# A change to a kernel

A Trainium2 kernel in raw Bass. Each change is traced through the code before it is run; then its result is given, and at the end why.

## The inputs

From the reference program:

~~~python
D_MODEL = 1024
BATCH = 1
SEQ = 128
DEPTH = 1
DEC_BATCH = 1
DEC_SEQ = 512
PAST_LEN = 256
GRID_W = 64
D_MIX = D_MODEL
D_LRU = D_MIX // 2
LRU_BLOCKS = 8
LRU_BW = D_LRU // LRU_BLOCKS
LRU_C = 8.0
CONV_W = 4
CONV_LEFT = 2
D_HGRN = D_MIX - D_LRU
HG_HEADS = 4
HG_DK = D_HGRN // HG_HEADS
HG_DV = D_HGRN // HG_HEADS
CHUNK = 16
N_EXPERTS = 16
EC_CAPACITY_FACTOR = 2
D_EXPERT = D_MODEL
N_MOD = 6
IN_SIZES = (D_LRU, D_LRU, D_HGRN, D_HGRN, D_HGRN, D_HGRN, D_HGRN)
D_IN = sum(IN_SIZES)
EPS = 1e-6
kernel_name = "hybrid_rglru_hgrn2_ec_moe_diffusion_step"
_drawn_inputs = setup_inputs
def setup_inputs(seed: int = 0) -> dict:
    key = jax.random.key(seed)
    ks = jax.random.split(key, 32)
    f32 = jnp.float32
    nrm = lambda k, shape, s: jax.random.normal(k, shape, f32) * s
    u = jax.random.uniform(ks[14], (DEPTH, 2, D_LRU), f32, minval=0.9, maxval=0.999)
    a0 = u ** (1.0 / LRU_C)
    return {
        "x_prompt": nrm(ks[0], (BATCH, SEQ, D_MODEL), 1.0),
        "x_sample": nrm(ks[1], (DEC_BATCH, DEC_SEQ, D_MODEL), 1.0),
        "state_lru": nrm(ks[2], (DEC_BATCH, DEPTH, 2, D_LRU), 0.5),
        "state_hgrn": nrm(ks[3], (DEC_BATCH, DEPTH, 2, HG_HEADS, HG_DK, HG_DV), 0.5),
        "c": nrm(ks[4], (DEC_BATCH, D_MODEL), 1.0),
        "c_ctx": nrm(ks[5], (D_MODEL,), 1.0),
        "w_ada": nrm(ks[6], (DEPTH, D_MODEL, N_MOD * D_MODEL), 0.5 * D_MODEL ** -0.5),
        "b_ada": nrm(ks[7], (DEPTH, N_MOD * D_MODEL), 0.01),
        "norm_mix": 1.0 + nrm(ks[8], (DEPTH, D_MODEL), 0.02),
        "w_in": nrm(ks[9], (DEPTH, D_MODEL, D_IN), D_MODEL ** -0.5),
        "conv_w": nrm(ks[10], (DEPTH, CONV_W, D_LRU), CONV_W ** -0.5),
        "conv_b": nrm(ks[11], (DEPTH, D_LRU), 0.01),
        "lru_wa": nrm(ks[12], (DEPTH, 2, LRU_BLOCKS, LRU_BW, LRU_BW), LRU_BW ** -0.5),
        "lru_ba": nrm(ks[13], (DEPTH, 2, D_LRU), 0.01),
        "lru_wx": nrm(ks[15], (DEPTH, 2, LRU_BLOCKS, LRU_BW, LRU_BW), LRU_BW ** -0.5),
        "lru_bx": nrm(ks[16], (DEPTH, 2, D_LRU), 0.01),
        "lru_lambda": jnp.log(a0) - jnp.log1p(-a0),
        "norm_lru": 1.0 + nrm(ks[17], (DEPTH, D_LRU), 0.02),
        "hgrn_gamma": nrm(ks[18], (2, DEPTH + 1, D_HGRN), 0.5),
        "norm_hgrn": 1.0 + nrm(ks[19], (DEPTH, HG_DV), 0.02),
        "w_out": nrm(ks[20], (DEPTH, D_MIX, D_MODEL), D_MIX ** -0.5),
        "norm_ffn": 1.0 + nrm(ks[21], (DEPTH, D_MODEL), 0.02),
        "w_router": nrm(ks[22], (DEPTH, D_MODEL, N_EXPERTS), D_MODEL ** -0.5),
        "w_gate": nrm(ks[23], (DEPTH, N_EXPERTS, D_MODEL, D_EXPERT), D_MODEL ** -0.5),
        "w_up": nrm(ks[24], (DEPTH, N_EXPERTS, D_MODEL, D_EXPERT), D_MODEL ** -0.5),
        "w_down": nrm(ks[25], (DEPTH, N_EXPERTS, D_EXPERT, D_MODEL), D_EXPERT ** -0.5),
        "norm_final": 1.0 + nrm(ks[26], (D_MODEL,), 0.02),
    }
def setup_inputs(seed=0):
    import zlib
    import numpy as np
    out = dict(_drawn_inputs(seed))
    spreads = {}
    factors = {'state_lru': 4.627,
     'state_hgrn': 8.0,
     'norm_mix': 3.513,
     'lru_ba': 8.0,
     'lru_bx': 8.0,
     'norm_lru': 8.0,
     'norm_hgrn': 8.0,
     'norm_ffn': 7.726,
     'norm_final': 2.785}
    for name, (base, spread) in spreads.items():
        noise = np.random.default_rng([zlib.crc32(name.encode()), seed]).standard_normal(out[name].shape)
        drawn = base * np.exp(spread * noise) if base else spread * noise
        out[name] = __import__('jax').numpy.asarray(drawn.astype(out[name].dtype))
    for name, factor in factors.items():
        out[name] = (out[name] * factor).astype(out[name].dtype)
    return out
~~~

## The kernel

This version passes the check below. Parts that the changes do not touch are left out, as marked.

~~~python
import numpy as np
import concourse.bass as bass
from concourse import mybir
from contextlib import ExitStack
F32 = mybir.dt.float32
I32 = mybir.dt.int32
U32 = mybir.dt.uint32
ALU = mybir.AluOpType
ACT = mybir.ActivationFunctionType
AX = mybir.AxisListType
P = 128
D = 1024
KT = D // P
TS, TP = 512, 128
T = TS + TP
NT = T // P
# ... lines 17 to 20 left out
HEADS = 4
DK = 128
NE = 16
# ... lines 24 to 27 left out
SLOTS = 6
LEAF = 16
LEVELS = (64, 32, 16)
NSC = 3
QSCALE = float(DK) ** -0.5
# ... lines 33 to 43 left out
IN_XR, IN_GR, IN_Q, IN_FF, IN_FB, IN_V, IN_OG = range(7)
# ... lines 45 to 47 left out
SLOT_OF, TURNS = {}, [0] * SLOTS
for _what, _slot in LOADS:
    SLOT_OF[_what] = (_slot, TURNS[_slot])
# ... lines 51 to 71 left out
FILL = []
# ... lines 73 to 76 left out
EARLY = FILL[1].pop(0)
USE = {item: n for n, item in enumerate(HEAD0 + [EARLY] + [item for fill in FILL for item in fill])}
N_USE = len(USE)
UNITS = 2 * HEADS
ADA_UNIT = {0: 4, 1: 6, 3: 8, 5: 10}
Y_ORDER = [4, 5, 6, 0, 1, 2, 3, 7]
def program(nc, x_prompt, x_sample, state_lru, state_hgrn, c, c_ctx, w_ada, b_ada, norm_mix, w_in,
# ... lines 84 to 90 left out
    with ctx:
# ... lines 92 to 94 left out
        def sem(name):
            return ctx.enter_context(nc.semaphore(name))
        ring = sb("ring", [P, SLOTS, KT, 512])
# ... lines 98 to 102 left out
        reg_e = sb("reg_e", [P, 2048])
        o_sum = sb("o_sum", [P, T])
        state_out = sb("state_out", [P, P])
        ident = sb("ident", [P, P])
        causal = sb("causal", [P, P], I32)
        ones = sb("ones", [P, P])
# ... lines 109 to 115 left out
        ffn_scale = sb("ffn_scale", [P, KT, 2])
        w_rs = sb("w_rs", [P, 2, KT, 32])
# ... lines 118 to 133 left out
        decay = sb("decay", [P, NT])
        stat = sb("stat", [P, 4, NT])
        w_rt = sb("w_rt", [P, KT, NE])
# ... lines 137 to 145 left out
        pa = [ps("pa0"), ps("pa1")]
        p45, p67 = ps("p45"), ps("p67")
        hT = reg_a[:, :].rearrange("p (k t) -> p k t", k=KT)
# ... lines 149 to 163 left out
        wbd = reg_e[:, :].rearrange("p (g d j e) -> p g d j e", g=2, d=2, j=LT)
        cum = reg_c[:, 0:T]
        lf = reg_c[:, T:2 * T]
        kk = reg_c[:, 2 * T:3 * T]
# ... lines 168 to 178 stand in the diff
        dump = [o_sum[:, 0:512], reg_e[:, 1280:1792]]
# ... lines 180 to 248 left out
        def score_at(n):
            if n < 2:
                return p45[:, 512 * n:512 * n + P]
            return p67[:, 640 + P * (n - 2):640 + P * (n - 1)]
# ... lines 253 to 259 left out
        s_par, s_wbd, s_consts = sem("params_loaded"), sem("gate_weights_loaded"), sem("consts_made")
        s_x = [sem(f"x_loaded{i}") for i in range(NT)]
        s_zero, zeroed = sem("gate_weights_zeroed"), sem("zeroed_by_vector")
# ... lines 263 to 271 left out
        act_step, dve_step, pool_step = sem("act_step"), sem("dve_step"), sem("pool_step")
# ... lines 273 to 282 left out
        ln_ps, ln_log, ln_rstd, lru_y, gr_y = sem("lru_norm_sums"), sem("lru_norm_log"), sem("lru_norm_rstd"), sem("lru_y_done"), sem("lru_y_gated")
# ... lines 284 to 294 stand in the diff
        hsq, hn_ps, hlog, hstd, hy = sem("head_squares"), sem("head_norm_sums"), sem("head_norm_log"), sem("head_norm_rstd"), sem("head_y_done")
        lst_ps, lst_done = sem("lru_state_turned"), sem("lru_state_row")
# ... lines 297 to 304 left out
        wrs_done, rb_ps, rb_done = sem("router_scaled"), sem("router_bias_sums"), sem("router_bias")
# ... lines 306 to 342 left out
        w_in_v = w_in[0].rearrange("(k p) n -> p k n", p=P)
# ... lines 344 to 353 stand in the diff
            for i in range(NT):
                src = x_sample[0, i * P:(i + 1) * P, :] if i < NT - 1 else x_prompt[0]
                sp_eng.dma_start(x_tok[:, i, :], src).then_inc(s_x[i], 16)
            def mixed(c):
                s = SLOT_OF[("ada", c)][0]
                for g in range(2):
                    sp_eng.dma_start(ring[:, s, :, 2 * P * g:2 * P * g + 2 * P], w_mix_v[:, :, g, c, :]).then_inc(loaded[s], 16)
            def first_columns(a, b, done):
                s = SLOT_OF[("in", IN_XR)][0]
                sp_eng.dma_start(ring[:, s, a:b, :], w_in_v[:, a:b, IN_XR * 512:(IN_XR + 1) * 512]).then_inc(done, 16)
# ... lines 364 to 380 left out
            def ring_load(i, m, kh, e):
                s, turn = PLACE[i][(m, kh, e)]
                sp_eng.wait_ge(freed[s], turn)
                sp_eng.dma_start(wide[:, s], expert_rows(i, m, kh, e)).then_inc(loaded[s], 16)
            def spare_row(what, k4, done):
                sp_eng.dma_start(spare_0[what][k4].unsqueeze(1), expert_rows(0, *what)[:, k4:k4 + 1, :]).then_inc(done, 16)
# ... lines 387 to 389 left out
            sp_eng.wait_ge(hy, HEADS)
            for k4 in range(4):
# ... lines 392 to 398 stand in the diff
                spare_row(("u", 1, 1), k4, loaded[SLOTS])
            sp_eng.wait_ge(spare_rows, 16 * 4)
            spare_row(("d", 0, 0), 0, spare_rows)
            sp_eng.wait_ge(g_s, 16)
            ring_load(0, "u", 0, 1)
            s, turn = PLACE[0][QUARTERS]
            sp_eng.wait_ge(freed[s], turn)
            for k4 in range(4):
                sp_eng.dma_start(wide[:, s, k4:k4 + 1], expert_rows(0, *QUARTERS)[:, k4:k4 + 1, :]).then_inc(loaded[s], 16)
            sp_eng.wait_ge(y_ps, 2 * NT)
            sp_eng.wait_ge(lg_ps, NT - 1)
            spare_row(("d", 0, 0), 1, spare_rows)
# ... lines 411 to 417 stand in the diff
            spare_row(("d", 0, 0), 3, spare_rows)
            sp_eng.wait_ge(lg_ps, NT)
            spare_row(("d", 0, 1), 1, spare_rows)
            sp_eng.wait_ge(slots_ps, 2)
# ... lines 422 to 425 left out
            def spare_load(i, m, kh, e):
                s, spent = PLACE[i][(m, kh, e)]
                if spent == len(SPARES[0]):
                    sp_eng.wait_ge(*uses(0, "u", 1, 1))
                else:
                    sp_eng.wait_ge(freed[s], spent - e)
# ... lines 432 to 447 left out
            for i in range(NT):
                sp_eng.dma_start(acc[:, i, :], sum_rows[i * P:(i + 1) * P, :]).then_inc(back, 16)
            for i in range(NT):
                sp_eng.wait_ge(f_y, i + 1)
                dst = y_sample[0, i * P:(i + 1) * P, :] if i < NT - 1 else y_prompt[0]
                sp_eng.dma_start(dst, acc[:, i, :]).then_inc(y_dma, 16)
            sp_eng.wait_ge(y_dma, NT * 16)
        @block.gpsimd
        def _(pool):
            nc.gpsimd.memset(eps[:, :], EPS).then_inc(s_consts, 1)
            nc.gpsimd.memset(ident[:, :], 0.0).then_inc(pool_step, 1)
            nc.gpsimd.memset(ones[:, :], 1.0).then_inc(s_consts, 1)
            pool.wait_ge(pool_step, 1)
            nc.gpsimd.affine_select(out=ident[:, :], in_=ident[:, :], compare_op=ALU.not_equal, fill=1.0, base=0,
                                    pattern=[[-1, P]], channel_multiplier=1).then_inc(s_consts, 1)
            nc.gpsimd.memset(causal[:, :], 1).then_inc(pool_step, 1)
# ... lines 464 to 469 stand in the diff
                if name not in AT_ONCE:
                    at = ROW0[name] - N_ONCE
                    pool.dma_start(lrow[at:at + r, :], flat(params[name]).rearrange("(r q) -> r q", q=P)).then_inc(s_late, 16)
            pool.wait_ge(loaded[SLOT_OF[("ada", 2)][0]], loaded_by(SLOT_OF[("ada", 2)][0], 0))
            for g, w in enumerate((lru_wa, lru_wx)):
# ... lines 475 to 479 left out
            pool.dma_start(w_rt[:, :, :], w_router[0].rearrange("(k p) n -> p k n", p=P)).then_inc(s_wbd, 16)
            pool.wait_ge(lst_done, 1)
# ... lines 482 to 484 left out
            nc.gpsimd.tensor_copy(hT_p[:, :, :], hT[:, :, TS:T]).then_inc(pool_step, 1)
            for u in range(2 * HEADS):
                h, d = u // 2, u % 2
# ... lines 488 to 494 stand in the diff
                    pool.dma_start(new_state_hgrn[0, 0, (u - 1) % 2, (u - 1) // 2], state_out[:, :]).then_inc(st_dma, 16)
                if u == UNITS - 1:
                    pool.wait_ge(rows_cp, 1)
# ... lines 498 to 504 stand in the diff
                                    pattern=[[1, P]], channel_multiplier=-1).then_inc(s_zero, 1)
# ... lines 506 to 512 left out
            def rows_out(i):
                pool.wait_ge(h_ready, i + 1)
                if i >= 2:
# ... lines 516 to 522 stand in the diff
            pool.wait_ge(empty[0], N_USE // 2 + 1)
            pool.wait_ge(gr_y, LT)
            nc.gpsimd.tensor_tensor(yT[:, 0:LT, TS:T], yT[:, 0:LT, TS:T], gate_p.rearrange("p (j t) -> p j t", j=LT),
                                    ALU.mult).then_inc(gr_y, 1)
            def gather_s(i):
                pool.indirect_dma_start(xg_s, None, h_rows[0:TS, :], bass.IndirectOffsetOnAxis(row_s[:, i:i + 1], 0)).then_inc(g_s, 16)
# ... lines 529 to 572 left out
            pool.wait_ge(st_dma, 16 * (1 + 2 * HEADS))
        @block.tensor
        def _(pe):
            def mm(out, lhsT, rhs, start=True, stop=True, **kw):
                return nc.tensor.matmul(out, lhsT, rhs, start=start, stop=stop, **kw)
            def wait_load(what):
                s, turn = SLOT_OF[what]
                pe.wait_ge(loaded[s], loaded_by(s, turn))
                return s
            def wait_pa(n):
                if n < 2:
# ... lines 584 to 594 stand in the diff
                    r.then_inc(full, 1)
            def project_prompt(item):
                g, j = item
# ... lines 598 to 605 stand in the diff
                    pe.sem_inc(freed[s], 1)
            def project(item):
                project_sample(item)
                project_prompt(item)
            def ada_sum(at):
                s = wait_load(("ada", at))
                if at == 0:
                    pe.wait_ge(zeroed, Z_ADA)
# ... lines 614 to 616 left out
                dst = ada_at(at, 0)
# ... lines 618 to 678 left out
            def lru_sum():
                pe.wait_ge(lsq_done, LT + 1)
                pe.wait_ge(gate_in, 4 * LT)
                mm(p45[:, 0:TS], ones[:, :], sq[0][:, 0:TS])
                mm(p45[:, TS:T], ones[:, :], sq[0][:, TS:T]).then_inc(ln_ps, 1)
                nc.tensor.transpose(p67[0:8, 0:P], lru_last[:, :, :].rearrange("p d j -> p (d j)"), ident[:, :]).then_inc(lst_ps, 1)
            def head_norm(h):
                pe.wait_ge(hsq, h + 1)
# ... lines 687 to 724 stand in the diff
                if u in ADA_UNIT:
                    pe.wait_ge(ada_add, ADA_UNIT[u] + 2)
                if u == 6:
                    pe.wait_ge(rows_cp, 1)
# ... lines 729 to 765 stand in the diff
                    r = mm(pa[0][:, j * P:(j + 1) * P], ring[:, s, k, j * P:(j + 1) * P], hT_p[:, k, :], k == 0, k == KT - 1)
# ... lines 767 to 863 left out
            for u in range(UNITS):
                fill = FILL[u]
# ... lines 866 to 875 left out
                elif u in ADA_UNIT:
                    pe.wait_ge(sc_done, NSC * u)
# ... lines 878 to 884 stand in the diff
                    nc.tensor.transpose(p45[0:64, 896:1024], row_cols[:, :, :, :].rearrange("p n g k -> p (n g k)"),
                                        ident[:, :]).then_inc(rows_ps, 1)
                    for k in range(KT):
                        r = mm(p45[0:NE, 768:770], w_rt[:, k, :], mods[:, 3 * KT + k, :], k == 0, k == KT - 1)
                    r.then_inc(rb_ps, 1)
                if u == 7:
                    pe.wait_ge(rb_done, 1)
                    for g in range(2):
                        r = mm(p45[:, 768 + NE * g:768 + NE * (g + 1)], bias_col[:, g:g + 1].to_broadcast([NE, P]), ident[0:NE, 0:NE])
                    r.then_inc(rb_ps, 1)
                for item in fill[1:-1]:
                    project(item)
                if u in ADA_UNIT and len(fill) > 2:
# ... lines 898 to 902 left out
                else:
                    project_sample(fill[-1])
                    if u in ADA_UNIT and len(fill) == 2:
                        ada_sum(ADA_UNIT[u] + 1)
                    turn_k(u)
                    project_prompt(fill[-1])
                if u in ADA_UNIT:
# ... lines 910 to 916 stand in the diff
                    pe.wait_ge(hlog, HEADS)
                else:
                    pe.wait_ge(ht_done, copies(i - 1))
                for k in range(KT):
                    r = nc.tensor.transpose(p45[:, k * P:(k + 1) * P], acc[:, i, k * P:(k + 1) * P], ident[:, :])
                r.then_inc(ht_ps, 1)
            def logits(i):
# ... lines 924 to 930 stand in the diff
                for n in range(2):
                    for j in range(4):
                        k = 4 * n + j
                        r = mm(part_in(i)[32 * j:32 * j + 32, :], w_rs[:, g, k, :], accT[i % 2][:, k * P:(k + 1) * P], n == 0, n == 1)
                r.then_inc(rb_ps, 1)
            def logits_add(i):
                pe.wait_ge(rb_done, 3 + i)
                mm(logits_in(i), part[i % 2], stack[:, :]).then_inc(lg_ps, 1)
            def aff_turn(i):
# ... lines 940 to 942 left out
                nc.tensor.transpose(affT_in(i), aff[:, i % 2, :], ident[:, :]).then_inc(at_ps, 1)
# ... lines 944 to 992 left out
            def prompt_slots():
# ... lines 994 to 998 left out
                for q in range(4):
                    r = mm(slots_in_p[32 * q:32 * q + CP, 16:24], val_p, ident[0:NE, q % 2:NE:2])
                r.then_inc(slots_ps, 1)
            def turn_rows():
                pe.wait_ge(g_s, 16)
                for k in range(KT):
# ... lines 1005 to 1011 stand in the diff
                r.then_inc(xp_ps, 1)
            def add_rows(i):
                dst = (pa[0], pa[1], p67, p45, pa[0])[i]
# ... lines 1015 to 1147 left out
        def _(act):
            steps = [0]
            def chain(ins):
                steps[0] += 1
                ins.then_inc(act_step, 1)
                act.wait_ge(act_step, steps[0])
            def A(out, in_, f, **kw):
                return nc.scalar.activation(out, in_, f, **kw)
# ... lines 1156 to 1285 left out
            A(a2[0], p45[:, 0:T], ACT.Ln, bias=eps[:, 0:1], scale=1.0 / (LT * P)).then_inc(ln_log, 1)
# ... lines 1287 to 1293 stand in the diff
                A(hn[:, :], p45[:, 0:T], ACT.Ln, bias=eps[:, 0:1], scale=1.0 / DK).then_inc(hlog, 1)
# ... lines 1295 to 1303 stand in the diff
                normed = h - 1 if d == 0 and h >= 1 else None
# ... lines 1305 to 1353 stand in the diff
                    projected(item)
                act.wait_ge(kt_ps, u + 1)
                A(k_tok, p67[:, 0:512], ACT.Copy).then_inc(kt_done, 1)
# ... lines 1357 to 1363 stand in the diff
            head_log(HEADS - 1)
            head_rstd(HEADS - 1)
            def rows_in():
                act.wait_ge(xs_ps, 1)
                for k in range(KT // 2, KT):
                    r = A(xsT[:, k, :], p67[:, k * P:(k + 1) * P], ACT.Identity, bias=x_mod[:, 1, 0, k:k + 1],
                          scale=x_mod[:, 0, 0, k:k + 1])
# ... lines 1371 to 1429 left out
        def _(dve):
            steps = [0]
            def chain(ins):
                steps[0] += 1
                ins.then_inc(dve_step, 1)
                dve.wait_ge(dve_step, steps[0])
# ... lines 1436 to 1572 left out
            def lru_scan(j):
# ... lines 1574 to 1584 left out
                V.tensor_tensor(xc[j], th[b][0], th[b][1], ALU.add).then_inc(lru_done, 1)
            for j in range(0, LT, 2):
# ... lines 1587 to 1590 left out
                if j == 0:
# ... lines 1592 to 1598 stand in the diff
                if j < LT - 1:
# ... lines 1600 to 1602 left out
            V.tensor_copy(lru_last_r[:, :], p67[0:8, 0:P]).then_inc(lst_done, 1)
# ... lines 1604 to 1607 left out
            dve.wait_ge(zeroed, Z_SCORES)
            def weigh(dst, src, s):
                return V.scalar_tensor_tensor(dst, src, s, dst, ALU.mult, ALU.mult)
            def less(dst, x, at):
                c3 = cum.rearrange("p (g x) -> p g x", x=x)
                V.tensor_tensor(dst.rearrange("p (g x) -> p g x", x=x), c3,
                                c3[:, :, at:at + 1].to_broadcast([P, T // x, x]), ALU.subtract).then_inc(sub_done, 1)
            def head_out(h):
                dve.wait_ge(hstd, h + 1)
                chain(V.scalar_tensor_tensor(o_sum[:, :], o_sum[:, :], col("norm_hgrn"), hn[:, :], ALU.mult, ALU.mult))
# ... lines 1618 to 1643 stand in the diff
                weigh(W[4], kk, om)
# ... lines 1645 to 1658 stand in the diff
                    dve.wait_ge(rows_ps, 1)
                    dve.wait_ge(rb_ps, 1)
                    V.tensor_copy(row_turn[:, :], p45[0:64, 896:1024]).then_inc(rows_cp, 1)
                    V.tensor_copy(bias_col[:, :], p45[0:NE, 768:770]).then_inc(rb_done, 1)
                if u == 7:
                    dve.wait_ge(rb_ps, 2)
                    V.tensor_copy(rt_bias[:, :, :].rearrange("p g e -> p (g e)"), p45[:, 768:768 + 2 * NE]).then_inc(rb_done, 1)
# ... lines 1666 to 1668 left out
                dve.wait_ge(s0_in[u % 2], 16 * (u // 2 + 1))
                if u >= 1:
# ... lines 1671 to 1679 stand in the diff
                    for n, j in ((0, 2), (1, 5)):
                        V.tensor_copy(row_cols[:, n, :, :].rearrange("p g k -> p k g"), mods[:, j * KT:(j + 1) * KT, :])
                    chain(V.tensor_scalar(ffn_scale[:, :, :], mods[:, 4 * KT:5 * KT, :], 1.0, None, ALU.add))
                    chain(V.tensor_tensor(ffn_scale[:, :, :], ffn_scale[:, :, :], cols("norm_ffn").unsqueeze(2).to_broadcast([P, KT, 2]),
# ... lines 1684 to 1688 left out
                    dve.wait_ge(s_wbd, 16 * 9)
# ... lines 1690 to 1718 stand in the diff
                if i == 0 and half == 0:
                    dve.wait_ge(rows_in_s, 16 * 6)
                    dve.wait_ge(s_xre, 32)
                V.tensor_tensor(y_tmp[:, cols_], pa[m % 2][:, cols_], g1r[g][:, cols_], ALU.mult).then_inc(y_free, 1)
                dve.wait_ge(y_free, 2 * i + half + 1)
                V.tensor_tensor(acc[:, i, cols_], acc[:, i, cols_], y_tmp[:, cols_], ALU.add).then_inc(acc_done, 1)
# ... lines 1725 to 1729 left out
            def norm_sum(i):
                dve.wait_ge(ss2, i + 1)
                V.tensor_tensor(stat[:, 1, i:i + 1], ss_h[:, 0, i:i + 1], ss_h[:, 1, i:i + 1], ALU.add).then_inc(h_sc, 1)
# ... lines 1733 to 1849 left out
            def turn_group(dst, src, q, to):
                rows, at = slice(32 * q, 32 * q + 32), src.rearrange("p (k n) -> p k n", n=P)
                for a in range(4):
                    blk = slice(32 * a, 32 * a + 32)
# ... lines 1854 to 1981 left out
~~~

## The check

Each version is built for the chip and then run in the instruction-level simulator with its race detector on. The run must end, and the outputs must be finite and agree with the reference within bounds. A version can fail by a data race, a semaphore race, a deadlock, NaN or inf, wrong values, a read of memory that it has not written, or a refusal by the build. The simulator fills memory that was never written with NaN and refuses most reads of bytes that still belong to an earlier tile. The race detector takes semaphore waits and drains, with what follows from them, as order. Queue order serves between TensorE's matmuls and transposes, except in the row-tile case below; on another engine it does not order a compute instruction's write after an earlier compute instruction's read, whatever the distance. It also counts as data races, when nothing orders them, two engines on one PSUM bank and 32-partition quadrant, reads included; two matmuls from different row tiles of one tiling mode into one bank and quadrant; and two Pool instructions in which different Q7 cores both read or both write the same 16 partitions, the cores being counted from each operand's start partition. A wait on an engine's compute instruction covers its earlier compute instructions. Most reads of SBUF or PSUM bytes last written under another tensor's name are refused, padding included.

## Change 1, to the kernel above

~~~diff
--- before.py
+++ after.py
@@ -168,11 +168,24 @@
         W = [reg_c[:, (3 + m) * T:(4 + m) * T] for m in range(7)]
         k_tok = lf[:, 0:512]
         raw = [[reg_d[:, s * 2560 + m * T:s * 2560 + (m + 1) * T] for m in range(4)] for s in range(2)]
-        scT = reg_e[:, 0:T]
-        causal3 = causal[:, :].unsqueeze(1).to_broadcast([P, 3, P])
-        v_tok = reg_e[:, T:2 * T]
+        scT = [reg_e[:, d * T:(d + 1) * T] for d in range(2)]
+        later = w_rs[:, :, :, :].rearrange("p a b c -> p (a b c)")
+        anti = later[:, 3 * P:4 * P].bitcast(I32)
+        keep = [causal[:, :], anti]
+        keep3 = [m.unsqueeze(1).to_broadcast([P, 3, P]) for m in keep]
         s0 = [reg_e[:, 1280 + b * P:1280 + (b + 1) * P] for b in range(2)]
-        s123 = [reg_e[:, 1536 + b * P:1536 + (b + 1) * P] for b in range(3)]
+        s123 = [[later[:, b * P:(b + 1) * P] for b in range(3)], [reg_e[:, 1536 + b * P:1536 + (b + 1) * P] for b in range(3)]]
+        def v_tok(h, n):
+            return raw[h % 2][3][:, n * P:(n + 1) * P]
+        def reach(h, d):
+            return raw[h % 2][0] if d == 0 else W[5]
+        def both(h):
+            return raw[h % 2][1]
+        def turned_tiles(d):
+            return (0, 1, 2, 4) if d == 0 else (3, 2, 1, 4)
+        def sides(x, hs, d):
+            v = x.rearrange("p (g x) -> p g x", x=2 * hs)
+            return (v[:, :, 0:hs], v[:, :, hs:2 * hs]) if d == 0 else (v[:, :, hs:2 * hs], v[:, :, 0:hs])
         g1r = [reg_c[:, (4 + g) * D:(5 + g) * D] for g in range(2)]
         g2r = reg_c[:, 4 * D:5 * D]
         y_tmp = reg_c[:, 2 * D:3 * D]
@@ -284,11 +297,10 @@
         sp_e = sem("softplus_exp")
         sp_done = sem("softplus_done")
         lfk = sem("logf_and_k")
-        qrev = sem("q_v_reversed")
         cum_done, sub_done, exp_done, w_done = sem("cum_done"), sem("decay_diffs"), sem("decay_exps"), sem("unit_operands")
         w6_done = sem("unit_keys")
-        vt_ps, vt_done, kt_ps, kt_done = sem("v_turned"), sem("v_tok"), sem("k_turned"), sem("k_tok")
-        sc_ps, sc_done = sem("scores_ps"), sem("scores_masked")
+        kt_ps, kt_done = sem("k_turned"), sem("k_tok")
+        sc_ps, sc_done, both_done = sem("scores_ps"), sem("scores_masked"), sem("scores_of_both_ways")
         u_ps, s_done, s0_in = sem("updates_ps"), sem("states_done"), [sem("s0_loaded0"), sem("s0_loaded1")]
         o_ps, o_done = sem("outputs_ps"), sem("outputs_added")
         st_dma = sem("state_stored")
@@ -344,10 +356,6 @@
         w_ada_v = w_ada[0].rearrange("(k p) n -> p k n", p=P)
         w_mix_v = w_ada[0].rearrange("(k p) (g c n) -> p k g c n", p=P, c=MIXED, n=2 * P)
         w_out_v = w_out[0].rearrange("(k p) n -> p k n", p=P)
-        def seq(ap, d):
-            if d == 0:
-                return [(slice(0, T), ap[:, 0:T])]
-            return [(slice(0, TS), ap[:, 0:TS][:, ::-1]), (slice(TS, T), ap[:, TS:T][:, ::-1])]
         block = ctx.enter_context(nc.Block())
         @block.sync
         def _(sp_eng):
@@ -392,7 +400,7 @@
                 spare_row(("g", 0, 0), k4, spare_rows)
             ring_load(0, "u", 0, 0)
             sp_eng.wait_ge(ht_ps, NT - 1)
-            sp_eng.wait_ge(pool_step, NT + 2)
+            sp_eng.wait_ge(pool_step, NT + 3)
             sp_eng.wait_ge(ss2, NT - 1)
             sp_eng.wait_ge(acc_store[0], 16 * (NT - 1))
             for k4 in range(4):
@@ -411,7 +419,7 @@
             sp_eng.wait_ge(acc_done, 2 * NT)
             spare_row(("d", 0, 0), 2, spare_rows)
             spare_row(("d", 0, 1), 0, spare_rows)
-            sp_eng.wait_ge(pool_step, NT + 3)
+            sp_eng.wait_ge(pool_step, NT + 4)
             sp_eng.wait_ge(ss2, NT)
             sp_eng.wait_ge(acc_store[1], 16)
             sp_eng.wait_ge(ht_ps, NT)
@@ -464,6 +472,10 @@
             pool.wait_ge(pool_step, 2)
             nc.gpsimd.affine_select(out=causal[:, :], in_=causal[:, :], compare_op=ALU.is_ge, fill=0.0, base=0,
                                     pattern=[[1, P]], channel_multiplier=-1).then_inc(s_consts, 1)
+            nc.gpsimd.memset(anti, 1).then_inc(pool_step, 1)
+            pool.wait_ge(pool_step, 3)
+            nc.gpsimd.affine_select(out=anti, in_=anti, compare_op=ALU.is_ge, fill=0.0, base=0,
+                                    pattern=[[-1, P]], channel_multiplier=1).then_inc(s_consts, 1)
             nc.gpsimd.memset(reg_e[:, :], 0.0).then_inc(s_zero, 1)
             pool.wait_ge(s_zero, 1)
             for name, r in ROWS_OF.items():
@@ -488,7 +500,7 @@
                 if u == 0:
                     pool.wait_ge(lru_y, 1)
                 if u >= 2:
-                    pool.wait_ge(o_ps, u - 1)
+                    pool.wait_ge(o_ps, h)
                 pool.dma_start(s0[u % 2], state_hgrn[0, 0, d, h]).then_inc(s0_in[u % 2], 16)
                 if u >= 1:
                     pool.wait_ge(s_done, u)
@@ -498,7 +510,7 @@
                     pool.dma_start(mod_rows.rearrange("r (k q) -> (r k) q", q=P), row_turn[:, :]).then_inc(rows_st, 16)
             pool.wait_ge(s_done, 2 * HEADS)
             pool.dma_start(new_state_hgrn[0, 0, 1, HEADS - 1], state_out[:, :]).then_inc(st_dma, 16)
-            pool.wait_ge(o_ps, UNITS)
+            pool.wait_ge(o_ps, HEADS)
             nc.gpsimd.memset(tri, 1.0).then_inc(s_zero, 1)
             pool.wait_ge(s_zero, 2)
             nc.gpsimd.affine_select(out=tri, in_=tri, compare_op=ALU.is_ge, fill=0.0, base=0,
@@ -516,7 +528,7 @@
                     pool.wait_ge(h_store[i % 2], 16 * (i // 2))
                 nc.gpsimd.tensor_tensor(in_fours(h_tok[i % 2]), fours(acc[:, i, :]),
                                         stat[:, 3, i:i + 1].unsqueeze(2).unsqueeze(3).to_broadcast([P, 2, 4, P]), ALU.mult).then_inc(pool_step, 1)
-                pool.wait_ge(pool_step, 4 + i)
+                pool.wait_ge(pool_step, 5 + i)
                 pool.dma_start(h_rows[i * P:(i + 1) * P, :], h_tok[i % 2]).then_inc(h_store[i % 2], 16)
             for i in range(NT - 1):
                 rows_out(i)
@@ -584,11 +596,22 @@
                     pe.wait_ge(gate_in, 5 + n)
                 else:
                     pe.wait_ge(empty[n % 2], n // 2)
+            def values(item, tiles):
+                g, j = item
+                n, s = USE[item], SLOT_OF[("in", g)][0]
+                for t in tiles:
+                    for k in range(KT):
+                        r = mm(pa[n % 2][:, t * P:(t + 1) * P], hT[:, k, t * P:(t + 1) * P], ring[:, s, k, j * P:(j + 1) * P],
+                               k == 0, k == KT - 1)
+                return r
             def project_sample(item, ks=range(KT)):
                 g, j = item
                 n, s = USE[item], wait_load(("in", g))
                 if ks[0] == 0:
                     wait_pa(n)
+                if g == IN_V:
+                    values(item, range(NT - 1))
+                    return
                 for k in ks:
                     r = mm(pa[n % 2][:, 0:TS], ring[:, s, k, j * P:(j + 1) * P], hT[:, k, 0:TS], k == 0, k == KT - 1)
                 if g == IN_GR and ks[-1] == KT - 1:
@@ -598,8 +621,11 @@
                 if g == IN_GR:
                     return
                 n, s = USE[item], SLOT_OF[("in", g)][0]
-                for k in range(KT):
-                    r = mm(pa[n % 2][:, TS:T], ring[:, s, k, j * P:(j + 1) * P], hT[:, k, TS:T], k == 0, k == KT - 1)
+                if g == IN_V:
+                    r = values(item, (NT - 1,))
+                else:
+                    for k in range(KT):
+                        r = mm(pa[n % 2][:, TS:T], ring[:, s, k, j * P:(j + 1) * P], hT[:, k, TS:T], k == 0, k == KT - 1)
                 r.then_inc(full, 1)
                 if j == HEADS - 1:
                     pe.wait_ge(full, n + 1)
@@ -687,38 +713,32 @@
                 pe.wait_ge(sc_done, NSC * (2 * h + 2))
                 mm(p45[:, 0:TS], ones[:, :], hn[:, 0:TS])
                 mm(p45[:, TS:T], ones[:, :], hn[:, TS:T]).then_inc(hn_ps, 1)
-            def turn_v(u):
+            def turn_k(u):
+                pe.wait_ge(w6_done, u + 1)
+                if u == 0:
+                    pe.wait_ge(lst_done, 1)
+                elif u % 2 == 0:
+                    pe.wait_ge(o_done, u // 2)
+                else:
+                    pe.wait_ge(s_done, u)
+                for m, n in enumerate(turned_tiles(u % 2)):
+                    r = nc.tensor.transpose(p67[:, m * P:(m + 1) * P], W[6][:, n * P:(n + 1) * P], ident[:, :])
+                r.then_inc(kt_ps, 1)
+            def updates(u):
                 h, d = u // 2, u % 2
                 if d == 0:
                     n = USE[(IN_V, h)]
                     pe.wait_ge(empty[n % 2], n // 2 + 1)
-                    vT = raw[h % 2][3]
-                else:
-                    pe.wait_ge(qrev, h + 1)
-                    vT = raw[h % 2][0]
-                if u == 0:
-                    pe.wait_ge(lst_done, 1)
-                else:
-                    pe.wait_ge(o_done, u)
-                for n in range(NT):
-                    r = nc.tensor.transpose(p67[:, n * P:(n + 1) * P], vT[:, n * P:(n + 1) * P], ident[:, :])
-                r.then_inc(vt_ps, 1)
-            def turn_k(u):
-                pe.wait_ge(w6_done, u + 1)
-                pe.wait_ge(vt_done, u + 1)
-                for m, n in enumerate((0, 1, 2, 4)):
-                    r = nc.tensor.transpose(p67[:, m * P:(m + 1) * P], W[6][:, n * P:(n + 1) * P], ident[:, :])
-                r.then_inc(kt_ps, 1)
-            def updates(u):
                 pe.wait_ge(kt_done, u + 1)
-                for m, n in enumerate((0, 1, 2, 4)):
-                    r = mm(p67[:, m * P:(m + 1) * P], k_tok[:, m * P:(m + 1) * P], v_tok[:, n * P:(n + 1) * P])
+                for m, n in enumerate(turned_tiles(d)):
+                    r = mm(p67[:, m * P:(m + 1) * P], k_tok[:, m * P:(m + 1) * P], v_tok(h, n))
                 r.then_inc(u_ps, 1)
             def scores(u):
+                d = u % 2
                 pe.wait_ge(w_done, u + 1)
                 if u == 0:
                     pe.wait_ge(ln_log, 1)
-                elif u % 2 == 0:
+                elif d == 0:
                     pe.wait_ge(hlog, u // 2)
                 else:
                     pe.wait_ge(sc_done, NSC * u)
@@ -729,37 +749,49 @@
                     pe.wait_ge(rb_done, 1)
                 if u == 7:
                     pe.wait_ge(rb_done, 2)
-                def level(n, lv, starts):
-                    hs, at, dst = LEVELS[lv], n * P, score_at(n)
+                def block(n, x, y, s, t):
+                    return mm(score_at(n)[s.start:s.stop, t.start:t.stop], x[:, n * P + s.start:n * P + s.stop],
+                              y[:, n * P + t.start:n * P + t.stop])
+                def halves(n, lv, starts):
+                    hs = LEVELS[lv]
                     for a in starts:
-                        r = mm(dst[a:a + hs, a + hs:a + 2 * hs], W[lv][:, at + a:at + a + hs],
-                               W[lv][:, at + a + hs:at + a + 2 * hs])
+                        lo, hi = slice(a, a + hs), slice(a + hs, a + 2 * hs)
+                        s, t = (lo, hi) if d == 0 else (hi, lo)
+                        r = block(n, W[lv], W[lv], s, t)
                     return r
                 for n in range(NT):
-                    level(n, 0, (0,))
+                    halves(n, 0, (0,))
                 for n in range(NT):
                     for a in range(0, P, 32):
-                        blk = slice(n * P + a, n * P + a + 32)
-                        mm(score_at(n)[a:a + 32, a:a + 32], W[4][:, blk], W[3][:, blk])
-                for n in range(NT):
-                    level(n, 1, (0, 64))
-                    r = level(n, 2, (0, 32, 64, 96))
+                        all_, lo, hi = slice(a, a + 32), slice(a, a + 16), slice(a + 16, a + 32)
+                        if d == 0:
+                            block(n, W[4], W[3], all_, all_)
+                            block(n, W[2], W[2], lo, hi)
+                        else:
+                            block(n, W[2], W[2], all_, lo)
+                            block(n, W[4], W[3], all_, hi)
+                            block(n, W[4], W[3], lo, lo)
+                    r = halves(n, 1, (0, 64))
                     if n in (0, 1, NT - 1):
                         r.then_inc(sc_ps, 1)
-            def outputs(u):
-                pe.wait_ge(s0_in[u % 2], 16 * (u // 2 + 1))
-                pe.wait_ge(s_done, u + 1)
-                for n in range(NT - 1):
-                    mm(p67[:, n * P:(n + 1) * P], s0[u % 2] if n == 0 else s123[n - 1], W[5][:, n * P:(n + 1) * P], n == 0, False)
+            def outputs(h):
+                for d in range(2):
+                    pe.wait_ge(s0_in[d], 16 * (h + 1))
+                pe.wait_ge(s_done, 2 * h + 2)
+                for d in range(2):
+                    state = [s0[d], *s123[d]]
+                    for n in range(NT - 1):
+                        mm(p67[:, n * P:(n + 1) * P], state[n if d == 0 else 3 - n], reach(h, d)[:, n * P:(n + 1) * P],
+                           d == 0 and n == 0, False)
                 for n in range(NT):
                     a = n * P
-                    pe.wait_ge(sc_done, NSC * u + min(n, 2) + 1)
-                    r = mm(p67[:, a:a + P], v_tok[:, a:a + P], scT[:, a:a + P], n == NT - 1, n >= NT - 2)
+                    pe.wait_ge(both_done, NSC * h + min(n, 2) + 1)
+                    r = mm(p67[:, a:a + P], v_tok(h, n), both(h)[:, a:a + P], n == NT - 1, n >= NT - 2)
                 r.then_inc(o_ps, 1)
             def gate_prompt(a, b):
                 s = SLOT_OF[("in", IN_GR)][0]
                 if a == 0:
-                    pe.wait_ge(pool_step, 3)
+                    pe.wait_ge(pool_step, 4)
                     pe.wait_ge(y_free, 6)
                 for n in range(a, b):
                     j, k = n // KT, n % KT
@@ -878,7 +910,6 @@
                 if u in ADA_UNIT:
                     ada_sum(ADA_UNIT[u])
                 project_prompt(fill[0])
-                turn_v(u)
                 if u == 6:
                     pe.wait_ge(mods_done, 5)
                     pe.wait_ge(hlog, u // 2)
@@ -910,7 +941,8 @@
                     ada_turn(ADA_UNIT[u])
                 updates(u)
                 scores(u)
-                outputs(u)
+                if u % 2 == 1:
+                    outputs(u // 2)
             def acc_turn(i):
                 pe.wait_ge(acc_done, 2 * i + 2)
                 if i == 0:
@@ -924,7 +956,7 @@
                 g = int(i == NT - 1)
                 pe.wait_ge(ht_done, copies(i))
                 if i == 0:
-                    pe.wait_ge(o_done, UNITS)
+                    pe.wait_ge(o_done, HEADS)
                     pe.wait_ge(wrs_done, 1)
                 else:
                     pe.wait_ge(mx_done, i)
@@ -1005,7 +1037,7 @@
                     r = nc.tensor.transpose(p67[:, k * P:(k + 1) * P], xg_s[:, k * P:(k + 1) * P], ident[:, :])
                 r.then_inc(xs_ps, 1)
             def pick_prompt_rows():
-                pe.wait_ge(pool_step, NT + 3)
+                pe.wait_ge(pool_step, NT + 4)
                 pe.wait_ge(marks_done, 1)
                 for k in range(KT):
                     r = mm(p67[:, k * 32:(k + 1) * 32], h_tok[(NT - 1) % 2][:, k * P:(k + 1) * P], marks)
@@ -1287,7 +1319,7 @@
             act.wait_ge(ln_log, 1)
             A(a2[0], a2[0], ACT.Exp, scale=-0.5).then_inc(ln_rstd, 1)
             def head_square(h):
-                act.wait_ge(o_done, 2 * h + 2)
+                act.wait_ge(o_done, h + 1)
                 A(hn[:, :], o_sum[:, :], ACT.Square).then_inc(hsq, 1)
             def head_log(h):
                 act.wait_ge(hn_ps, h + 1)
@@ -1295,9 +1327,6 @@
             def head_rstd(h):
                 act.wait_ge(hlog, h + 1)
                 A(hn[:, :], hn[:, :], ACT.Exp, scale=-0.5).then_inc(hstd, 1)
-            def v_copy(u):
-                act.wait_ge(vt_ps, u + 1)
-                A(v_tok, p67[:, 0:T], ACT.Copy).then_inc(vt_done, 1)
             for u in range(UNITS):
                 h, d = u // 2, u % 2
                 rw, fill = raw[h % 2], FILL[u]
@@ -1305,49 +1334,35 @@
                 if u == 0:
                     act.wait_ge(lru_y, 1)
                 else:
-                    act.wait_ge(o_ps, u)
+                    act.wait_ge(sc_ps, NSC * u)
                 if d == 0:
                     for g in (IN_Q, IN_FF, IN_FB, IN_V):
                         n = USE[(g, h)]
                         act.wait_ge(empty[n % 2], n // 2 + 1)
                 f = rw[d]
-                for o, i_ in seq(f, d):
-                    r = A(W[6][:, o], i_, ACT.Sigmoid)
-                chain(r)
-                for o, i_ in seq(f, d):
-                    r = A(kk[:, o], i_, ACT.Sigmoid, scale=-1.0)
-                chain(r)
+                chain(A(W[6], f, ACT.Sigmoid))
+                chain(A(kk, f, ACT.Sigmoid, scale=-1.0))
                 A(lf, W[6], ACT.Ln, bias=lb[:, 4 * d + h:4 * d + h + 1], scale=oml[:, 4 * d + h:4 * d + h + 1]).then_inc(lfk, 1)
-                if d == 1:
-                    for o, i_ in seq(rw[2], d):
-                        r = A(rw[1][:, o], i_, ACT.Copy)
-                    for o, i_ in seq(rw[3], d):
-                        r = A(rw[0][:, o], i_, ACT.Copy)
-                    r.then_inc(qrev, 1)
                 if normed is not None:
                     head_square(normed)
                     head_log(normed)
                 if d == 1 and u < UNITS - 1:
                     projected(fill[0])
                 act.wait_ge(cum_done, u + 1)
-                A(decay[:, :], cum[:, P - 1::P], ACT.Exp)
+                A(decay[:, :], cum[:, (P - 1 if d == 0 else 0)::P], ACT.Exp)
                 act.wait_ge(sub_done, 5 * u + 1)
                 A(W[6], W[6], ACT.Exp, scale=-1.0).then_inc(exp_done, 1)
                 act.wait_ge(sub_done, 5 * u + 2)
                 chain(A(W[4], W[3], ACT.Exp, scale=-1.0))
                 A(W[3], W[3], ACT.Exp).then_inc(exp_done, 1)
-                if u == 6:
-                    v_copy(u)
                 for lv, hs in enumerate(LEVELS):
                     act.wait_ge(sub_done, 5 * u + 3 + lv)
-                    v = W[lv].rearrange("p (g x) -> p g x", x=2 * hs)
-                    A(v[:, :, 0:hs], v[:, :, 0:hs], ACT.Exp, scale=-1.0)
-                    A(v[:, :, hs:2 * hs], v[:, :, hs:2 * hs], ACT.Exp).then_inc(exp_done, 1)
-                A(W[5], cum, ACT.Exp).then_inc(exp_done, 1)
+                    k_side, q_side = sides(W[lv], hs, d)
+                    A(k_side, k_side, ACT.Exp, scale=-1.0)
+                    A(q_side, q_side, ACT.Exp).then_inc(exp_done, 1)
+                A(reach(h, d), cum, ACT.Exp).then_inc(exp_done, 1)
                 if normed is not None:
                     head_rstd(normed)
-                if u != 6:
-                    v_copy(u)
                 if d == 0 or u == UNITS - 1:
                     projected(fill[0])
                 for item in fill[1:-1]:
@@ -1357,7 +1372,7 @@
                 if u in ADA_UNIT:
                     ada_copy(ADA_UNIT[u])
                 projected(fill[-1])
-            act.wait_ge(pool_step, 3)
+            act.wait_ge(pool_step, 4)
             act.dma_start(acc[:, 0:NT - 1, :], x_sample[0].rearrange("(i p) d -> p i d", p=P)).then_inc(s_xre, 16)
             act.dma_start(acc[:, NT - 1, :], x_prompt[0]).then_inc(s_xre, 16)
             head_square(HEADS - 1)
@@ -1592,7 +1607,7 @@
                     swap_halves(3)
                 lru_scan(j)
                 lru_scan(j + 1)
-            V.memset(scT, 0.0).then_inc(zeroed, 1)
+            V.memset(reg_e[:, 0:2 * T], 0.0).then_inc(zeroed, 1)
             for j in range(1, LT):
                 dve.wait_ge(lsq_done, j + 1)
                 r = V.tensor_tensor(sq[0], sq[0], sq[j], ALU.add)
@@ -1618,26 +1633,30 @@
                 m = USE[(IN_OG, h)]
                 dve.wait_ge(empty[m % 2], m // 2 + 1)
                 V.tensor_tensor(yT[:, LT + h, :], yT[:, LT + h, :], o_sum[:, :], ALU.mult).then_inc(hy, 1)
+            def head_sum(h):
+                dve.wait_ge(o_ps, h + 1)
+                V.tensor_copy(o_sum[:, :], p67[:, 0:T]).then_inc(o_done, 1)
             def gate_sample(j):
                 m = USE[(IN_GR, j)]
                 dve.wait_ge(empty[m % 2], m // 2 + 1)
                 V.tensor_tensor(yT[:, j, 0:TS], yT[:, j, 0:TS], raw[0][j][:, 0:TS], ALU.mult).then_inc(gr_y, 1)
             for u in range(UNITS):
                 h, d = u // 2, u % 2
-                q = raw[h % 2][2] if d == 0 else raw[h % 2][1]
+                q = raw[h % 2][2]
                 om = oml[:, 4 * d + h:4 * d + h + 1]
                 dve.wait_ge(lfk, u + 1)
+                way = 1 if d == 0 else -1
                 for n in range(NT):
-                    r = V.tensor_tensor_scan(cum[:, n * P:(n + 1) * P], ones[:, :], lf[:, n * P:(n + 1) * P],
+                    r = V.tensor_tensor_scan(cum[:, n * P:(n + 1) * P][:, ::way], ones[:, :], lf[:, n * P:(n + 1) * P][:, ::way],
                                              0.0, ALU.mult, ALU.add)
                 r.then_inc(cum_done, 1)
+                if d == 0 and h >= 1:
+                    head_sum(h - 1)
                 dve.wait_ge(cum_done, u + 1)
-                less(W[6], P, P - 1)
-                less(W[3], LEAF, LEAF // 2 - 1)
+                less(W[6], P, P - 1 if d == 0 else 0)
+                less(W[3], LEAF, LEAF // 2 - 1 + d)
                 for lv, hs in enumerate(LEVELS):
-                    less(W[lv], 2 * hs, hs - 1)
-                if d == 1:
-                    dve.wait_ge(qrev, h + 1)
+                    less(W[lv], 2 * hs, hs - 1 + d)
                 dve.wait_ge(exp_done, 6 * u + 1)
                 weigh(W[6], kk, om).then_inc(w6_done, 1)
                 dve.wait_ge(exp_done, 6 * u + 2)
@@ -1645,14 +1664,12 @@
                 weigh(W[3], q, QSCALE)
                 for lv, hs in enumerate(LEVELS):
                     dve.wait_ge(exp_done, 6 * u + 3 + lv)
-                    v = W[lv].rearrange("p (g x) -> p g x", x=2 * hs)
-                    k3 = kk.rearrange("p (g x) -> p g x", x=2 * hs)
-                    q3 = q.rearrange("p (g x) -> p g x", x=2 * hs)
-                    weigh(v[:, :, 0:hs], k3[:, :, 0:hs], om)
-                    r = weigh(v[:, :, hs:2 * hs], q3[:, :, hs:2 * hs], QSCALE)
+                    k_side, q_side = sides(W[lv], hs, d)
+                    weigh(k_side, sides(kk, hs, d)[0], om)
+                    r = weigh(q_side, sides(q, hs, d)[1], QSCALE)
                 r.then_inc(w_done, 1)
                 dve.wait_ge(exp_done, 6 * u + 6)
-                weigh(W[5], q, QSCALE)
+                weigh(reach(h, d), q, QSCALE)
                 if d == 0 and h >= 1:
                     head_out(h - 1)
                 if u == 6:
@@ -1671,9 +1688,10 @@
                     dve.wait_ge(st_dma, 16 * (1 + u))
                 prev = s0[u % 2]
                 for m in range(3):
-                    chain(V.scalar_tensor_tensor(s123[m], prev, decay[:, m:m + 1], p67[:, m * P:(m + 1) * P],
+                    n = turned_tiles(d)[m]
+                    chain(V.scalar_tensor_tensor(s123[d][m], prev, decay[:, n:n + 1], p67[:, m * P:(m + 1) * P],
                                                  ALU.mult, ALU.add))
-                    prev = s123[m]
+                    prev = s123[d][m]
                 V.tensor_copy(state_out[:, :], p67[:, 3 * P:4 * P]).then_inc(s_done, 1)
                 if u == 5:
                     dve.wait_ge(ada_add, 12)
@@ -1690,29 +1708,28 @@
                     chain(V.tensor_tensor(stack[:, :], ident[:, 0:NE], ident[:, 32:32 + NE], ALU.add))
                     chain(V.tensor_tensor(stack[:, :], stack[:, :], ident[:, 64:64 + NE], ALU.add))
                     V.tensor_tensor(stack[:, :], stack[:, :], ident[:, 96:96 + NE], ALU.add)
-                    V.memset(w_rs[:, :, :, NE:32], 0.0)
-                    for g in range(2):
-                        r = V.tensor_tensor(w_rs[:, g, :, 0:NE], w_rt[:, :, :], ffn_scale[:, :, g:g + 1].to_broadcast([P, KT, NE]), ALU.mult)
-                    r.then_inc(wrs_done, 1)
                 for n in range(2):
                     dve.wait_ge(sc_ps, NSC * u + n + 1)
-                    V.copy_predicated(scT[:, n * P:(n + 1) * P], causal[:, :], score_at(n)).then_inc(sc_done, 1)
+                    V.copy_predicated(scT[d][:, n * P:(n + 1) * P], keep[d], score_at(n)).then_inc(sc_done, 1)
                 dve.wait_ge(sc_ps, NSC * u + 3)
-                V.copy_predicated(scT[:, 2 * P:T].rearrange("p (n t) -> p n t", n=3), causal3,
+                V.copy_predicated(scT[d][:, 2 * P:T].rearrange("p (n t) -> p n t", n=3), keep3[d],
                                   p67[:, 640:1024].rearrange("p (n t) -> p n t", n=3)).then_inc(sc_done, 1)
+                if d == 0:
+                    continue
+                dve.wait_ge(sc_done, NSC * (u + 1))
+                for a, b in ((0, P), (P, 2 * P), (2 * P, T)):
+                    V.tensor_tensor(both(h)[:, a:b], scT[0][:, a:b], scT[1][:, a:b], ALU.add).then_inc(both_done, 1)
                 if u == UNITS - 1:
                     gate_sample(0)
                     gate_sample(1)
-                dve.wait_ge(o_ps, u + 1)
-                if d == 0:
-                    V.tensor_copy(o_sum[:, :], p67[:, 0:T]).then_inc(o_done, 1)
-                else:
-                    dve.wait_ge(o_done, u)
-                    V.tensor_tensor(o_sum[:, 0:TS], o_sum[:, 0:TS], p67[:, 0:TS][:, ::-1], ALU.add)
-                    V.tensor_tensor(o_sum[:, TS:T], o_sum[:, TS:T], p67[:, TS:T][:, ::-1], ALU.add).then_inc(o_done, 1)
+            head_sum(HEADS - 1)
             gate_sample(2)
             gate_sample(3)
             head_out(HEADS - 1)
+            V.memset(w_rs[:, :, :, NE:32], 0.0)
+            for g in range(2):
+                r = V.tensor_tensor(w_rs[:, g, :, 0:NE], w_rt[:, :, :], ffn_scale[:, :, g:g + 1].to_broadcast([P, KT, NE]), ALU.mult)
+            r.then_inc(wrs_done, 1)
             def residual(i, half):
                 m, g, cols_ = N_USE + i, int(i == NT - 1), slice(half * 512, half * 512 + 512)
                 dve.wait_ge(y_ps, 2 * i + half + 1)
~~~

### Trace

1. Hunks in order.
- Views: `scT[d]` = `reg_e[0:640]`, `[640:1280]`; `later` aliases `w_rs`, holding `s123[0]` (0:384) and `anti` (384:512); `v_tok` = `raw[h%2][3]`; `reach` = `raw[h%2][0]` or `W[5]`; `both` = `raw[h%2][1]`.
- Semaphores: `qrev`, `vt_ps`, `vt_done` go; `both_done` comes.
- `seq` removed.
- SP: two `pool_step` waits rise by 1.
- Pool: `anti` built (`pool_step`, `s_consts` +1 each); `o_ps` waits become `h` and `HEADS`; `rows_out` waits `5 + i`.
- PE: `values` projects V token-major into `pa`; `turn_v` goes; `turn_k`, `updates`, `scores`, `outputs` rewritten; `outputs` once per head; `o_done`, `pool_step` waits adjusted.
- ACT: `head_square` waits `o_done >= h+1`; `v_copy` and reversals go; the unit opens on `sc_ps`; `reach` written.
- DVE: memset over `reg_e[0:1280]`; `head_sum`; reversed scans; `s123[d]`; `keep[d]`; sum into `both`; `w_rs` fill moved after the loop.

2. Counts. `pool_step`: ident 1, causal 2, anti 3, `hT_p` 4, `rows_out(i)` 5+i. All printed waits agree (NT+3 = 8 for i=3, NT+4 = 9 for i=4). `o_ps` and `o_done` reach 4 and are waited at h, h+1 and HEADS. `both_done` rises 3 per head, waited at 3h+1..3h+3. The counts are consistent.

3. `s_consts`. Increments were eps, ones, ident, causal (4); `anti` adds a fifth, all from Pool in queue order. The waits on `s_consts` are left out and unchanged. Is `anti` ordered before its first read at u=1? DVE at u=1 waits `s0_in[1] >= 16`; that DMA is issued by Pool after the `affine_select`, but issue is not completion. Pool does later `pool.wait_ge(s_zero, 1)` on the memset of `reg_e` that follows the select, and a wait on an engine's compute instruction covers its earlier compute instructions. The `s0` DMA follows that wait, which closes the question.

4. `both(h)` = `raw[h%2][1]`, written by DVE at u=2h+1. ACT read it as `f = rw[1]` at the start of that unit; DVE waits `lfk >= u+1`, covering it. `reach(h,0)` = `raw[h%2][0]` is overwritten by ACT after its own chained Sigmoid reads. DVE's `weigh(reach(h,0))` at u=2h carries no increment, but `s_done` follows on DVE and `outputs` waits `s_done >= 2h+2`. Ordered.

5. `W[5]` at d=1: ACT writes it at u=2h+1; `outputs(h-1)` read it. ACT waits `sc_ps >= 3u`, met by `scores(2h)`, which follows `outputs(h-1)` on PE. Covered.

6. Refill of `raw[h%2]` for head h+2 against `outputs(h)`. It is written by `projected` during units 2h+2 and 2h+3, if each fill prepares the next head. Formerly ACT waited `o_ps >= u`. Now at u=2h+2 it waits `sc_ps >= 3(2h+2)`, met by `scores(2h+1)`, which precedes `outputs(h)`. A later order exists: `head_square(h)` waits `o_done >= h+1` at u=2h+2, and `head_sum(h)` waits `o_ps >= h+1`. At d=0 every `projected` comes after `head_square`. The write is ordered after the read.

7. Deadlock at u=2. ACT raises `lfk` 3, then waits `o_done >= 1`. DVE: `lfk` 3, scans, `head_sum(0)` needs `o_ps >= 1`. `outputs(0)` needs `s_done >= 2` and `both_done` 3, all from DVE unit 1. No cycle. `turn_k(2)` waits `o_done >= 1`, raised before `w6_done`.

8. `p67` bank 0 (columns 0:512) at `turn_k(u)`. u=1: previous readers are ACT's `k_tok` copy (PE waited `kt_done` in `updates(0)`) and DVE's state chain (`s_done >= 1`). u=2: `head_sum(0)` through `o_done`. Closed.

9. `p67` bank 1 (512:1024). `scores(u)` writes 640:1024; `head_sum` reads 0:640. Even u: `hlog >= u//2` follows `head_norm`, which waits `sc_done >= 3(2h+2)` and `hsq`, hence `o_done`. Odd u: `sc_done >= 3u`. `outputs` writes column 512:640 only at n=4, after `both_done >= 3h+3`, which follows `sc_done >= 3(u+1)`. No shared bank.

10. Written bits in `outputs`. The first matmul (d=0, n=0) starts bank 0; n=1..3 find clear bits and overwrite; d=1 and the value matmuls accumulate; n=4 starts bank 1. This is the idiom the Trainium skill, page "PSUM — Partial Sum Buffer", gives for groups on disjoint columns. In `values`, each tile's group ends before the next start, and clearing bits leaves data.

11. Row tiles in `scores`. `block` contracts over all 128 partitions of `W`, so there is one row tile. Output start partitions for d=1: level 64 gives `s=hi` at 64; level 32 gives `hi` at 32 and 96; leaf blocks start at `a` in 0, 32, 64, 96. All are multiples of 32, as the Trainium skill, page "TensorE: Matmul & The Clock Gate", requires.

12. Leaf values, d=1, a=0. Wanted: pairs with s >= t. `W[2]` all×lo: rows 16:32 are the key side, columns 0:16 the query side, correct; rows 0:16 are then overwritten by `W[4]`×`W[3]` lo×lo. All×hi: rows 16:32 are the diagonal leaf; rows 0:16 have s < t and are masked by `anti` (p − column >= 0). Every matmul starts, so later ones overwrite. For d=0 the lo×hi overwrite matches the old level 2.

13. Unwritten PSUM under the mask. For d=0 the old code already left rows 64:128 × columns 0:64 unwritten in that unit and masked; those bytes in `p45` and `p67` hold earlier data or not by left-out lines. For d=1 the region rows 0:64 × columns 64:128 was written at d=0 just before. `scT` masked parts stay at the memset zero.

14. Memset of `reg_e[0:1280]`: `wbd` readers span all of `reg_e`; the wait that orders them covered the old 0:640 and its lines are left out. It follows all `lru_scan` calls.

15. `scT[d]` rewrite at unit u+2 against the DVE add that read it: same engine, write after read. `chain` waits on `dve_step` in the state loop of each later unit come between, covering earlier DVE instructions. The add reads after `dve.wait_ge(sc_done, NSC*(u+1))`.

16. `s123[0]` rewritten at u=2h+2 after `head_sum(h)` waited `o_ps`. `s0[0]` reload at u=2: `o_ps >= 1`; `s0[1]` at u=3: `o_ps >= 1`. DVE's reads of `s0` precede `s_done`, hence `outputs`. Closed.

17. `w_rs` fill after the loop overwrites `anti` and `s123[0]`: `head_sum(3)` waits `o_ps >= 4`, and `head_out(3)` chains. `ffn_scale` and `w_rt` were ordered at u=5. `anti` is written and read under the name `w_rs`.

18. `decay` and `cum`: ACT rewrites `decay` at u after `cum_done >= u+1`, which follows DVE's state loop of u−1. ACT overwrites `lf` (holding `k_tok`) and `W[6]` after `sc_ps >= 3u`, which follows `updates(u-1)`. Was DVE's `weigh(reach)` or `kk` read covered? `kk` reads precede `w_done`, waited by `scores`. DVE's scan rewrites `cum` after `lfk`, covering ACT's earlier Exp. `o_sum`: `head_sum(h-1)` writes after `head_out(h-2)` read it, with chains between; `hn` is squared at u=2h after `o_done`, which covers `head_out(h-2)`.

19. Backward states. Tiles 3, 2, 1: `s123[1][0]` is the state after tile 3; tile n uses `state[3-n]`, so tile 3 takes `s0[1]`, tile 0 takes `s123[1][2]`. `decay` uses column 0 of each tile, the end of the reversed sum. Reference points `hs-1+d` mirror correctly.

20. Forecast. No fault follows from the printed lines. The riskiest new access is the refill of `raw[h%2]` while `outputs(h)` reads it, closed by `act.wait_ge(o_done, h + 1)` in `head_square`. A pass is expected; the residual risk lies in the left-out fill order and `s_consts` waits.

Verdict before the run: it passes the check (chance of passing: 66 in 100).

### Result

The version failed with a data race.

~~~text
PsumBankConflict: PSUM bank conflict (core 0): DVE READ(p45) and the earlier PE WRITE(p45) both use PSUM bank 5, partitions 0-31, and nothing orders them: the earlier instruction is PE instruction #1567 and engine DVE is only synchronized with PE instructions through #1527.
Prior Instruction I-2489 :  PE Matmult out=[dt.float32@p45_set+784:[[1024, 128], [1, 16]]] in=[dt.float32@ident_set:[[128, 16], [1, 16]], dt.float32@bias_col_set+1:[[2, 16], [0, 128]]] start_tensor_calc=True stop_tensor_calc=True tile_size=(32, 128) tile_position=(0, 0)  update:S[router_bias_sums]++1
Current Instruction I-6867 : DVE CopyPredicated wait:S[scores_ps]>=20 out=[dt.float32@reg_e_set+128:[[2048, 128], [1, 128]]] in=[dt.int32@causal_set:[[128, 128], [1, 128]], dt.float32@p45_set+512:[[1024, 128], [1, 128]]]  update:S[scores_masked]++1
~~~

## Trying a fix

The DVE read waits `scores_ps` >= 20 = 3·6+1+1: unit 6, tile 1, `p45[:, 512:640]`, masked by `causal`. The PE write at `p45` column 784 = 768+16 is the second `bias_col` matmul of PE's `if u == 7:` block. Both lie in bank 5, and PE #1567 lies beyond #1527, the last PE instruction known to DVE. That block waits only `rb_done` >= 1, which DVE raises in unit 6 before its score copies. Formerly `turn_v(7)` stood in front and waited `o_done` >= 7, raised after those copies; removing `turn_v(u)` removed the order, and `scores(7)` waits `sc_done` too late. The block needs `sc_done` >= 3·7 before it writes. Placing the wait there leaves other units alone; the `u == 6` block is covered by `hlog`, through `head_norm(2)`.

~~~diff
--- before.py
+++ after.py
@@ -921,4 +921,5 @@
                 if u == 7:
                     pe.wait_ge(rb_done, 1)
+                    pe.wait_ge(sc_done, NSC * u)
                     for g in range(2):
                         r = mm(p45[:, 768 + NE * g:768 + NE * (g + 1)], bias_col[:, g:g + 1].to_broadcast([NE, P]), ident[0:NE, 0:NE])
~~~

At u = 7 PE now waits for 21 masked copies, so all of unit 6's score reads precede the `bias_col` matmuls. The copies depend on `scores(6)`, which PE issued earlier, and DVE waits `rb_ps` >= 2 only in unit 7, so no cycle arises. No count changes. The remaining risk is a second fault in the last units or after the loop, where the left-out lines may have leaned on the removed waits. Chance of passing: 77 in 100.

The patched version passed the check.

The pass confirms that the added `sc_done` wait closes the conflict without a deadlock; the patched version was not run on a chip. The patch cures the fault. It gives up the overlap of the `bias_col` matmuls, and of the projections that PE issues behind them, with unit 6's masked copies; 20 would already cover both copies out of `p45`, while 21 also waits for the `p67` copy. "removing `turn_v(u)` removed the order" is incomplete: running `outputs` only at odd u removed a second guard.

## Why change 1 failed

The deciding rule comes from the Trainium skill, page "PSUM — Partial Sum Buffer": two engines must not use one bank and quadrant at once, even on disjoint columns. A chip is exposed too: where the accesses overlap in time, the page reports an error status and mostly wrong read data.

Before the change two waits ahead of the matmul protected these lines: `o_done >= 7` in `turn_v(7)`, and `sc_done >= 21` in `outputs(6)`.

The trace in hindsight. No step checked the order of accesses to bank 5 of `p45`; step 13 names `p45` only for its unwritten, masked bytes. Steps 8 and 9 covered only `p67`, and step 9's "No shared bank" is false even there: by its own columns `scores` (640:1024) and `head_sum` (0:640) share the bank 512:1024, and the waits it lists, not separate banks, keep them apart.

Step 1 noted "`turn_v` goes" and "`outputs` once per head", but no step listed the waits that left PE with them, among them `pe.wait_ge(o_done, u)` and, at even u, `sc_done >= NSC * u + 3`. Those waits guarded more than `p67`: they also ordered later PE writes to `p45` after the unit's masked copies.

The printed code showed the gap: `score_at(1)` and the `if u == 7:` block share a bank, and the wait `sc_done >= NSC * u` under `elif u in ADA_UNIT` skips u=7.

Step 20's "No fault follows from the printed lines" is false.

To carry over. When a change removes a block of an engine's instructions or runs it on fewer trips, list the waits that go with it. Then check each PSUM access that follows on that engine against the other engines' reads and writes by bank and 32-partition quadrant, not by column range.
